# A change to a kernel

A Trainium2 kernel in Tile for eight cores. Each change is traced through the code before it is run; then its result is given, and at the end why.

## The inputs

From the reference program:

~~~python
D_MODEL = 1024
BATCH = 1
SEQ = 512
DEPTH = 1
HEAD_DIM = 64
ATTN_SCALE = HEAD_DIM ** -0.5
QBLK = 128
A_HEADS = 8
A_LATENT = 128
IDX_HEADS = 8
IDX_DIM = 64
IDX_SCALE = (IDX_HEADS * IDX_DIM) ** -0.5
TOPK_MAX = 256
B_HEADS = 4
C_GROUPS = ((128, 1), (512, 4), (2048, 16))
C_HEADS_PER_GROUP = 4
C_HEADS = C_HEADS_PER_GROUP * len(C_GROUPS)
N_BUCKETS = 32
MAX_DISTANCE = 2048
N_BIAS_HEADS = A_HEADS + B_HEADS + C_HEADS
D_FF = -(-8 * D_MODEL // (3 * 256)) * 256
N_BRANCH = 3
IN_SPLITS = (A_HEADS * HEAD_DIM, A_LATENT, IDX_HEADS * IDX_DIM, IDX_DIM, IDX_HEADS,
             B_HEADS * 2 * HEAD_DIM, B_HEADS * 2 * HEAD_DIM, B_HEADS * 2 * HEAD_DIM,
             C_HEADS * HEAD_DIM, C_HEADS * HEAD_DIM, C_HEADS * HEAD_DIM,
             D_MODEL, D_MODEL, D_MODEL)
IN_WIDTH = sum(IN_SPLITS)
EPS = 1e-6
kernel_name = 'hybrid_dsa_diff_dilated_gated_block'
_drawn_inputs = setup_float32
def setup_float32(seed: int = 0) -> dict:
    key = jax.random.key(0)
    ks = jax.random.split(key, 24)
    f32 = jnp.float32
    nrm = lambda k, shape, s: jax.random.normal(k, shape, f32) * s
    gain = lambda k, shape: 1.0 + 0.02 * jax.random.normal(k, shape, f32)
    L, D = DEPTH, D_MODEL
    return {
        'x': nrm(ks[0], (BATCH, SEQ, D), 1.0),
        'c': nrm(ks[1], (BATCH, D), 1.0),
        'w_ada': nrm(ks[2], (L, D, 6 * D), D ** -0.5),
        'b_ada': nrm(ks[3], (L, 6 * D), 0.02),
        'g_norm1': gain(ks[4], (L, D)),
        'w_in': nrm(ks[5], (L, D, IN_WIDTH), D ** -0.5),
        'w_uk': nrm(ks[6], (L, A_HEADS, HEAD_DIM, A_LATENT), HEAD_DIM ** -0.5),
        'w_uv': nrm(ks[7], (L, A_HEADS, A_LATENT, HEAD_DIM), A_LATENT ** -0.5),
        'g_kv': gain(ks[8], (L, A_LATENT)),
        'lam_q1': nrm(ks[9], (L, HEAD_DIM), 0.1),
        'lam_k1': nrm(ks[10], (L, HEAD_DIM), 0.1),
        'lam_q2': nrm(ks[11], (L, HEAD_DIM), 0.1),
        'lam_k2': nrm(ks[12], (L, HEAD_DIM), 0.1),
        'g_subln': gain(ks[13], (L, 2 * HEAD_DIM)),
        'w_branch_a': nrm(ks[14], (L, A_HEADS * HEAD_DIM, D), (A_HEADS * HEAD_DIM) ** -0.5),
        'w_branch_b': nrm(ks[15], (L, B_HEADS * 2 * HEAD_DIM, D), (B_HEADS * 2 * HEAD_DIM) ** -0.5),
        'w_branch_c': nrm(ks[16], (L, C_HEADS_PER_GROUP * HEAD_DIM, D), (C_HEADS_PER_GROUP * HEAD_DIM) ** -0.5),
        'w_out': nrm(ks[17], (L, D, D), D ** -0.5),
        'g_norm2': gain(ks[18], (L, D)),
        'w_gate_up': nrm(ks[19], (L, D, 2 * D_FF), D ** -0.5),
        'w_down': nrm(ks[20], (L, D_FF, D), D_FF ** -0.5),
        'rel_bias': nrm(ks[21], (N_BUCKETS, N_BIAS_HEADS), 0.5),
        'g_final': gain(ks[22], (D,)),
    }
def setup_float32(seed=0):
    import zlib
    import numpy as np
    out = dict(_drawn_inputs(seed))
    spreads = {}
    factors = {'g_norm1': 4.097,
     'g_kv': 8.0,
     'lam_q1': 22.987,
     'lam_k1': 34.566,
     'lam_k2': 40.128,
     'g_subln': 28.778,
     'g_norm2': 4.641,
     'g_final': 8.138,
     'lam_q2': 8.0}
    for name, (base, spread) in spreads.items():
        noise = np.random.default_rng([zlib.crc32(name.encode()), seed]).standard_normal(out[name].shape)
        drawn = base * np.exp(spread * noise) if base else spread * noise
        out[name] = __import__('jax').numpy.asarray(drawn.astype(out[name].dtype))
    for name, factor in factors.items():
        out[name] = (out[name] * factor).astype(out[name].dtype)
    return out
def setup_inputs():
    return {k: jnp.asarray(v).astype(jnp.bfloat16) for k, v in setup_float32(0).items()}
~~~

## The kernel

This version passes the check below.

~~~python
import math
import numpy as np
import ml_dtypes
from concourse import mybir
import concourse.bass as bass
F32, BF, FH = mybir.dt.float32, mybir.dt.bfloat16, mybir.dt.float16
ACTF = mybir.ActivationFunctionType
ALU = mybir.AluOpType
RG = [list(range(8))]
NEG = -30000.0
EPS = 1e-6
def input_shard_spec():
    return {}
def _bucket(d):
    n = np.maximum(d, 0)
    nf = np.maximum(n, 1).astype(np.float32)
    lg = 16 + (np.log(nf / np.float32(16)) / np.float32(math.log(128)) * 16).astype(np.int32)
    return np.where(n < 16, n, np.minimum(lg, 31))
def _tables():
    oh = np.zeros((8, 33, 2560), np.float32)
    sm = np.zeros((8, 128, 256), np.float32)
    for r in range(8):
        y = np.arange(1024)
        d = 511 + r - y
        cols = []
        cols.append((d, d >= 0))
        cols.append((d, (d >= 0) & (d <= 128)))
        for g in range(2):
            dd = 4 * (126 + r // 4 - np.arange(256))
            ok = (dd >= 0) if g == 0 else (dd >= 0) & (dd % 16 == 0)
            cols.append((dd, ok))
        d = np.concatenate([c[0] for c in cols])
        ok = np.concatenate([c[1] for c in cols])
        b = np.where(ok, _bucket(d), 32)
        oh[r, b, np.arange(2560)] = 1.0
        p = np.arange(128)
        tq = 8 * (p % 64) + r
        f = (p // 64)[:, None] * 256 + np.arange(256)[None]
        sm[r] = np.where(f <= tq[:, None], -f * 1e-30, -1e30)
    cst = np.zeros((128, 448), np.float32)
    cst[:, :128] = np.eye(128)
    cst[:, 128:192] = np.concatenate([np.eye(64), np.eye(64)])
    for q in range(128):
        cst[63 - q % 64, 192 + q] = 1.0
        cst[16 * (q // 16) + 15 - q % 16, 320 + q] = 1.0
    return oh.astype(ml_dtypes.bfloat16), sm, cst.astype(ml_dtypes.bfloat16)
def kernel(tc, ins, outs):
    nc = tc.nc
    V, A, T, G, S = nc.vector, nc.scalar, nc.tensor, nc.gpsimd, nc.sync
    oh_np, sm_np, cst_np = _tables()
    oh_d = nc.inline_tensor(oh_np.reshape(8 * 33, 2560), name="ohtab")
    sm_d = nc.inline_tensor(sm_np.reshape(8 * 128, 256), name="smtab")
    cst_d = nc.inline_tensor(cst_np, name="csttab")
    LN = nc.dram_tensor("lines_nat", [16, 1024], BF)
    LG = nc.dram_tensor("lines_g", [2, 4, 256], BF)
    with tc.sbuf_pool(name="cst", bufs=1) as cp, tc.sbuf_pool(name="wk", bufs=2) as wk, tc.psum_pool(name="ps", bufs=1) as pp:
        SHARE = dict(junk="wo", jva="wbr", jvb="wgu", xtt="s1", yo="s1", hT="s3", h2="s3", wa2="s4", yrr="s4", oh="s5", wd="s5",
                     lin="s6", x1="s6", wa1="s7", acts="s7", qa="s8", bqo="s9", mg0="s9", bko="s10", mg1="s10",
                     cqo="s11", mg2="s11", cko="s12", sq2="s12", vud="s13", h2o="s13", ckd="s14",
                     xo="s16", xr="s16", wg1="s17", x2="s17", w1="s18", xTo="s18", zo="s19", of="s19",
                     vo="s20", sqf="s20", sm="s21", olT="s21")
        def sb(shape, dt, name):
            return cp.tile(shape, dt, name=name, tag=SHARE.get(name, name))
        def ps(name, dt=F32, n=512, tag="mm"):
            return pp.tile([128, n], dt, name=name, tag=tag, bufs={"mm": 4, "pt": 2, "acc": 2}[tag])
        def mm(out, l, r, start=True, stop=True):
            i = T.matmul(out, lhsT=l, rhs=r, start=start, stop=stop, skip_group_check=True)
            if pin[0]:
                tc.keep_in_program_order(i)
        pin = [False]
        def busy(l, r, n):
            w = ps("bz", tag="acc")
            for _ in range(n):
                mm(w[:], l, r)
        _ev = [0]
        def evac(out, in_, scale=None, eng=None):
            _ev[0] ^= 1
            e = eng or (A if _ev[0] else V)
            if e is A:
                if scale is None:
                    A.copy(out, in_)
                else:
                    A.mul(out, in_, scale)
            else:
                if scale is None:
                    V.tensor_copy(out, in_)
                else:
                    V.tensor_scalar_mul(out, in_, scale)
        def tau(t):
            return t[:].rearrange("p (s i) -> p s i", s=8)
        def tau_ps(ap):
            return ap.rearrange("p (i s) -> p s i", s=8)
        n_ag = [0]
        def bcast(pairs):
            outs_ = [p[0] for p in pairs]
            n_ag[0] += 1
            with tc.collective(replica_groups=RG, shared_outs=outs_, sems=len(pairs), stream=n_ag[0]) as cc:
                incs = []
                for k, (o, i, pat, kind) in enumerate(pairs):
                    kw = {"repeat": pat} if kind == "g" else {"rearrange": pat}
                    if "ii" in pat:
                        kw["sizes"] = {"j": 4, "ii": 16}
                    incs.append(cc.remote_dma_broadcast_einops(o, i, remote_sem=cc.sems[k], **kw))
                for k, (o, i, pat, kind) in enumerate(pairs):
                    cc.wait_inc(cc.sems[k], incs[k], acquire=[o])
        def gate(dst, src, eng=None):
            if eng is A:
                A.copy(dst, src)
            else:
                V.tensor_copy(dst, src)
        def ld(**kw):
            tc.keep_in_program_order(S.dma_start(**kw))
        w_in = ins["w_in"][0].rearrange("(k p) n -> p k n", p=128)
        w_ada = ins["w_ada"][0].rearrange("(k p) n -> p k n", p=128)
        rows = sb([81, 128], BF, "rows")
        ld(out=rows[0:8, :], in_=ins["c"][:, :].rearrange("o (k p) -> (o k) p", p=128))
        cst = sb([128, 448], BF, "cst")
        ld(out=cst[:], in_=cst_d[:, :])
        xtt = sb([128, 4, 1024], BF, "xtt")
        xt = [xtt[:, a, :] for a in range(4)]
        xv = ins["x"][0].rearrange("(i s) d -> s i d", s=8)
        for a in range(4):
            if a == 2:
                pid = nc.partition_id()
                wa1 = sb([128, 8, 256], BF, "wa1")
                ld(out=wa1[:], in_=w_ada[:, :, bass.ds(pid * 256, 256)])
            ld(out=xt[a], in_=ins["x"][0, 128 * a:128 * a + 128, :])
        ld(out=rows[8:56, :], in_=ins["b_ada"][:, :].rearrange("o (k p) -> (o k) p", p=128))
        ld(out=rows[56:64, :], in_=ins["g_norm1"][:, :].rearrange("o (k p) -> (o k) p", p=128))
        ld(out=rows[64:72, :], in_=ins["g_norm2"][:, :].rearrange("o (k p) -> (o k) p", p=128))
        ld(out=rows[72:80, :], in_=ins["g_final"][:].rearrange("(k p) -> k p", p=128))
        ld(out=rows[80:81, :], in_=ins["g_subln"][:, :])
        w1 = sb([128, 8, 200], BF, "w1")
        ld(out=w1[:, :, 0:128], in_=w_in[:, :, 512:640])
        ld(out=w1[:, :, 128:200], in_=w_in[:, :, 1152:1224])
        tab = sb([33, 24], BF, "tab")
        G.memset(tab[32:33, :], NEG)
        G.dma_start(out=tab[0:32, :], in_=ins["rel_bias"][:, :])
        oh = sb([33, 2560], BF, "oh")
        G.dma_start(out=oh[:], in_=oh_d[bass.ds(pid * 33, 33), :])
        sm = sb([128, 256], F32, "sm")
        G.dma_start(out=sm[:], in_=sm_d[bass.ds(pid * 128, 128), :])
        gkv = sb([64, 128], BF, "gkv")
        G.dma_start(out=gkv[:], in_=ins["g_kv"][:, :].broadcast_to([64, 128]))
        warm = sb([128, 1], F32, "warm")
        V.memset(warm[:], 0.0)
        A.activation(warm[:], warm[:], ACTF.Exp)
        idb = cst[:, 0:128]
        fb = cst[:, 192:320]
        fa = cst[:, 320:448]
        onesb = sb([128, 128], BF, "onesb")
        V.memset(onesb[:], 1.0 / 128)
        onesk = sb([128, 128], BF, "onesk")
        V.memset(onesk[:], 1.0 / 1024)
        idh = sb([128, 192], FH, "idh")
        V.tensor_copy(idh[:], cst[:, 0:192])
        idH = idh[:, 0:128]
        epst = sb([128, 1], F32, "epst")
        V.memset(epst[:], EPS)
        mh = sb([128, 4], F32, "mh")
        V.memset(mh[:], -0.5)
        def rpow(out, in_, eps=None):
            A.activation(out, in_, ACTF.Abs_reciprocal_sqrt, bias=epst[0:out.shape[0], :])
        one1 = sb([128, 1], F32, "one1")
        V.memset(one1[:], 1.0)
        def preload(f, src):
            return A.activation(warm[0:1], src, f, scale=0.0, bias=one1[0:1])
        def mod_mm(w, n, name):
            pm = ps("pm" + name, tag="acc")
            for q in range(n):
                for k in range(8):
                    mm(pm[:, q:q + 1], w[:, k, q * 128:q * 128 + 128], cact[:, k:k + 1], k == 0, k == 7)
            ml = sb([128, n], F32, "ml" + name)
            V.tensor_scalar_mul(ml[:], pm[:, 0:n], 0.5)
            return ml
        def mod_ag(ml, n, name):
            mo = sb([128, 8, n], F32, "mo" + name)
            bcast([(mo[:], ml[:], "R p f -> S p R f", "g")])
            return mo
        with tc.high_priority():
            pvt = ps("pvt", BF, 512, "pt")
            T.transpose(pvt[:, 0:8], rows[0:8, :], idb[0:8, 0:8])
            ct = sb([128, 8], F32, "ct")
            V.tensor_copy(ct[:], pvt[:, 0:8])
            cth = sb([128, 8], F32, "cth")
            A.activation(cth[:], ct[:], ACTF.Tanh, scale=0.5)
            cact = sb([128, 8], FH, "cact")
            V.scalar_tensor_tensor(out=cact[:], in0=cth[:], scalar=1.0, in1=ct[:], op0=ALU.add, op1=ALU.mult)
            ml1 = mod_mm(wa1, 2, "a")
            wg1 = sb([128, 8, 128], BF, "wg1")
            gate(wg1[0:1, 0, 0:1], ml1[0:1, 0:1])
            gate(wg1[0:1, 0, 64:65], ml1[0:1, 0:1])
            mo1 = mod_ag(ml1, 2, "a")
        tc.keep_in_program_order(preload(ACTF.Abs_reciprocal_sqrt, cth[0:1, 0:1]))
        busy(onesk[:], wa1[:, 0:2, :].rearrange("p k n -> p (k n)"), 6)
        ld(out=wg1[:, :, 0:64], in_=w_in[:, :, bass.ds(pid * 64, 64)])
        ld(out=wg1[:, :, 64:128], in_=w_in[:, :, bass.ds(pid * 64 + 640, 64)])
        wg3 = sb([128, 8, 128], BF, "wg3")
        ld(out=wg3[:, :, 0:64], in_=w_in[:, :, bass.ds(pid * 64 + 1224, 64)])
        ld(out=wg3[:, :, 64:128], in_=w_in[:, :, bass.ds(pid * 64 + 1736, 64)])
        wv = sb([128, 8, 160], BF, "wv")
        ld(out=wv[:, :, 0:64], in_=w_in[:, :, bass.ds(pid * 64 + 2248, 64)])
        for q, g in enumerate((0, 1, 2)):
            ld(out=wv[:, :, 64 + 32 * q:96 + 32 * q], in_=w_in[:, :, bass.ds(pid * 32 + 4296 + 256 * g, 32)])
        wg4 = sb([128, 8, 192], BF, "wg4")
        for t, base in enumerate((2760, 3528)):
            for q, g in enumerate((1, 2, 0)):
                ld(out=wg4[:, :, 96 * t + 32 * q:96 * t + 32 * q + 32],
                            in_=w_in[:, :, bass.ds(pid * 32 + base + 256 * g, 32)])
        wuk = sb([64, 8, 128], BF, "wuk")
        ld(out=wuk[:], in_=ins["w_uk"][0].rearrange("h d c -> d h c"))
        pvt2 = ps("pvt2", BF, 512, "pt")
        T.transpose(pvt2[:, 0:81], rows[:], idb[0:81, 0:81])
        vt = sb([128, 81], F32, "vt")
        V.tensor_copy(vt[:], pvt2[:, 0:81])
        ss = sb([128, 4], F32, "ss")
        rx = sb([128, 4], F32, "rx")
        junk = sb([128, 1024], FH, "junk")
        jv = [sb([128, 1024], FH, "jva"), sb([128, 1024], FH, "jvb")]
        dgx = sb([128, 4, 128], FH, "dgx")
        for a in range(4):
            if a % 2 == 0:
                tc.keep_in_program_order(A.activation(junk[:], xt[a], ACTF.Square, scale=1.0 / 32, accum_out=ss[:, a:a + 1]))
            else:
                j2 = jv[a // 2]
                V.tensor_tensor_reduce(out=j2[:], in0=xt[a], in1=xt[a], scale=1.0 / 1024, scalar=0.0, op0=ALU.mult, op1=ALU.add, accum_out=ss[:, a:a + 1])
            rpow(rx[:, a:a + 1], ss[:, a:a + 1])
            V.tensor_scalar_mul(dgx[:, a, :], idH, rx[:, a:a + 1])
        mod1 = sb([128, 16], F32, "mod1")
        V.tensor_add(mod1[:], mo1[:].rearrange("p r f -> p (r f)"), vt[:, 8:24])
        a1 = sb([128, 8], F32, "a1")
        V.scalar_tensor_tensor(out=a1[:], in0=mod1[:, 8:16], scalar=1.0, in1=vt[:, 56:64], op0=ALU.add, op1=ALU.mult)
        hT = sb([128, 8, 512], FH, "hT")
        for k in range(8):
            pt = ps("pt", tag=("mm" if k % 2 else ("pt" if k < 4 else "acc")))
            for a in range(4):
                mm(pt[:, a * 128:a * 128 + 128], xt[a][:, k * 128:k * 128 + 128], dgx[:, a, :])
            if k % 3 == 0:
                A.activation(hT[:, k, :], pt[:], ACTF.Identity, bias=mod1[:, k:k + 1], scale=a1[:, k:k + 1])
            else:
                V.tensor_scalar(out=hT[:, k, :], in0=pt[:], scalar1=a1[:, k:k + 1], scalar2=mod1[:, k:k + 1], op0=ALU.mult, op1=ALU.add)
        hTo = sb([128, 8, 64], FH, "hTo")
        V.tensor_copy(hTo[:], hT[:, :, bass.DynSlice(pid, 64, step=8)])
        po = ps("po", tag="acc")
        for k in range(8):
            mm(po[64:128, 200:264], w1[:, k, 128:192], hTo[:, k, :], k == 0, k == 7)
        kxo = sb([128, 64], FH, "kxo")
        V.tensor_copy(kxo[64:128, :], po[64:128, 200:264])
        pg = ps("pg1")
        for k in range(8):
            mm(pg[:], wg1[:, k, :], hT[:, k, :], k == 0, k == 7)
        qa = sb([128, 512], FH, "qa")
        A.copy(tau(qa)[:, 0:4], tau_ps(pg[:])[:, 0:4])
        V.tensor_copy(tau(qa)[:, 4:8], tau_ps(pg[:])[:, 4:8])
        rq = sb([128, 8, 64], FH, "rq")
        ikx = sb([128, 8, 64], FH, "ikx")
        bcast([(rq[:], qa[:], "R p (S i) -> S p R i", "a"),
               (ikx[64:128], kxo[64:128, :], "R p i -> S p R i", "g")])
        for k in range(8):
            mm(po[0:64, 0:200], hTo[:, k, :], w1[:, k, :], k == 0, k == 7)
        for k in range(8):
            mm(po[64:128, 192:200], hTo[:, k, :], w1[:, k, 192:200], k == 0, k == 7)
        iws = sb([128, 4], F32, "iws")
        pow4 = po[:, 192:200].rearrange("p (a b) -> p a b", b=2)
        for h2 in range(2):
            V.tensor_scalar_mul(iws[64 * h2:64 * h2 + 64, :], pow4[64 * h2:64 * h2 + 64, :, h2], 512 ** -0.5)
        wsel = sb([128, 4, 64], FH, "wsel")
        for p in range(4):
            V.tensor_scalar_mul(wsel[:, p, :], idh[:, 128:192], iws[:, p:p + 1])
        skv = sb([64, 1], F32, "skv")
        rkv = sb([64, 1], F32, "rkv")
        junk2 = sb([64, 128], F32, "junk2")
        A.activation(junk2[:], po[0:64, 0:128], ACTF.Square, scale=128 ** -0.5, accum_out=skv[:])
        rpow(rkv[:], skv[:])
        kvo = sb([64, 128], FH, "kvo")
        V.scalar_tensor_tensor(out=kvo[:], in0=po[0:64, 0:128], scalar=rkv[:], in1=gkv[:], op0=ALU.mult, op1=ALU.mult)
        ptk = ps("ptk", FH, 512, "pt")
        T.transpose(ptk[:, 0:64], kvo[:], idH[0:64, 0:64])
        kvxo = sb([128, 64], FH, "kvxo")
        A.copy(kvxo[:], ptk[:, 0:64])
        kvx = sb([128, 8, 64], FH, "kvx")
        kvn = sb([128, 4, 128], FH, "kvn")
        def nat(ap, n):
            return ap[:, :, 0:n // 8].rearrange("p s i -> p i s")
        wz = sb([128, 8, 3, 128], BF, "wz")
        gate(wz[0:1, 0, 0, 0:1], qa[0:1, 0:1], A)
        for b in range(3):
            ld(out=wz[:, :, b, :], in_=w_in[:, :, bass.ds(pid * 128 + 5064 + 1024 * b, 128)])
        lin = sb([12, 2560], BF, "lin")
        for q in range(2):
            pl = ps("pl")
            mm(pl[0:12, :], tab[:, 0:12], oh[:, q * 512:q * 512 + 512])
            evac(lin[0:12, q * 512:q * 512 + 512], pl[0:12, :])
        for q in range(2):
            pl = ps("pl")
            mm(pl[0:4, :], tab[:, 12:16], oh[:, 1024 + q * 512:1536 + q * 512])
            evac(lin[0:4, 1024 + q * 512:1536 + q * 512], pl[0:4, :])
        pl = ps("pl")
        for g in range(2):
            mm(pl[0:4, 256 * g:256 * g + 256], tab[:, 16 + 4 * g:20 + 4 * g], oh[:, 2048 + 256 * g:2304 + 256 * g])
        evac(lin[0:4, 2048:2560], pl[0:4, :])
        ld(out=LN[0:12, :], in_=lin[0:12, 0:1024])
        ld(out=LN[12:16, :], in_=lin[0:4, 1024:2048])
        ld(out=LG[:].rearrange("g h f -> h g f"), in_=lin[0:4, 2048:2560].rearrange("h (g f) -> h g f", g=2))
        bBC = sb([128, 8, 512], BF, "bBC")
        V.memset(bBC[64:128], 0.0)
        ld(out=bBC[0:64], in_=bass.AP(tensor=LN, offset=1024 * 8 + 7, ap=[[8, 64], [1024, 8], [1, 512]]))
        bG = sb([128, 8, 128], BF, "bG")
        V.memset(bG[64:128], 0.0)
        ld(out=bG[0:64], in_=bass.AP(tensor=LG, offset=0, ap=[[2, 64], [256, 8], [1, 128]]))
        bA = sb([128, 512], BF, "bA")
        for h in range(8):
            ld(out=bA[16 * h:16 * h + 16, :], in_=bass.AP(tensor=LN, offset=1024 * h + 7, ap=[[8, 16], [1, 512]]))
        lamv = sb([128, 4, 64], BF, "lamv")
        for k, n in enumerate(("lam_q1", "lam_k1", "lam_q2", "lam_k2")):
            ld(out=lamv[:, k, :], in_=ins[n][:, :].broadcast_to([128, 64]))
        xo = sb([64, 1024], BF, "xo")
        ld(out=xo[:], in_=xv[bass.ds(pid, 1)].rearrange("o i d -> (o i) d"))
        wuv = sb([128, 8, 64], BF, "wuv")
        ld(out=wuv[:], in_=ins["w_uv"][0].rearrange("h c e -> c h e"))
        pg = ps("pg3")
        for k in range(8):
            mm(pg[:], wg3[:, k, :], hT[:, k, :], k == 0, k == 7)
        bqo = sb([64, 512], FH, "bqo")
        bko = sb([64, 512], FH, "bko")
        evac(tau(bqo), tau_ps(pg[0:64, :]), 0.125, eng=A)
        evac(bko[:], pg[64:128, :], eng=A)
        pss = ps("pss", tag="acc")
        for hp in range(4):
            pi = ps("pi", tag=("mm" if hp % 2 else "pt"))
            for h2 in range(2):
                mm(pi[64 * h2:64 * h2 + 64, :], rq[64:128, 2 * hp + h2, :], nat(ikx[64:128], 512))
            rl = wk.tile([128, 512], FH, name="rl", tag="rl")
            if hp % 2 == 0:
                A.activation(rl[:], pi[:], ACTF.Relu)
            else:
                V.tensor_scalar_max(rl[:], pi[:], 0.0)
            for half in range(2):
                mm(pss[64 * half:64 * half + 64, 0:256], wsel[:, hp, :], rl[:, half * 256:half * 256 + 256], hp == 0, hp == 3)
        sc = sb([128, 256], F32, "sc")
        V.tensor_add(sc[:], pss[:, 0:256], sm[:])
        top = sb([128, 128], F32, "top")
        scw = [sb([128, 256], F32, f"scw{k}") for k in range(2)]
        cur = sc
        for it in range(16):
            V.max(out=top[:, 8 * it:8 * it + 8], in_=cur[:])
            if it < 15:
                nxt = scw[it % 2]
                V.match_replace(out=nxt[:], in_to_replace=top[:, 8 * it:8 * it + 8], in_values=cur[:], imm_value=-3e38)
                cur = nxt
        topb = sb([64, 128], F32, "topb")
        V.tensor_copy(topb[:], top[64:128, :])
        mrg = sb([64, 128], F32, "mrg")
        V.tensor_max(mrg[:], top[0:64, :], topb[:, ::-1])
        thr = sb([128, 1], F32, "thr")
        V.tensor_reduce(out=thr[0:64, :], in_=mrg[:], axis=mybir.AxisListType.X, op=ALU.min)
        V.tensor_copy(thr[64:128, :], thr[0:64, :])
        mk = sb([128, 256], BF, "mk")
        V.tensor_scalar(out=mk[:], in0=sc[:], scalar1=thr[:], scalar2=NEG, op0=ALU.is_lt, op1=ALU.mult)
        pv = ps("pv")
        for j in range(4):
            for k in range(8):
                mm(pv[:, 96 * j:96 * j + 96], hT[:, k, 128 * j:128 * j + 128], wv[:, k, 0:96], k == 0, k == 7)
        vo = sb([128, 4, 64], FH, "vo")
        vco = sb([128, 4, 32], FH, "vco")
        pv3 = pv[:, 0:384].rearrange("p (j e) -> p j e", j=4)
        A.copy(vo[:], pv3[:, :, 0:64])
        A.copy(vco[:], pv3[:, :, 64:96])
        bq = sb([64, 8, 64], FH, "bq")
        kk = sb([96, 8, 512], FH, "kk")
        bk = kk[0:64]
        va = sb([128, 4, 8, 64], FH, "va")
        vc = sb([128, 4, 8, 32], FH, "vc")
        bcast([(bq[:], bqo[:], "R p (S i) -> S p R i", "a"),
               (bk, bko[:], "R p t -> S p R t", "g"),
               (va[:], vo[:], "R p j e -> S p j R e", "g"),
               (vc[:], vco[:], "R p j e -> S p j R e", "g"),
               (kvx[:], kvxo[:], "R p i -> S p R i", "g"),
               (kvn[:], kvo[:], "R (j ii) c -> S (ii R) j c", "g")])
        pgq = ps("pg4q")
        for k in range(8):
            mm(pgq[0:96, :], wg4[:, k, 0:96], hT[:, k, :], k == 0, k == 7)
        cqo = sb([96, 512], FH, "cqo")
        evac(tau(cqo), tau_ps(pgq[0:96, :]), 0.125, eng=A)
        pgk = ps("pg4k")
        for k in range(8):
            mm(pgk[0:96, :], wg4[:, k, 96:192], hT[:, k, :], k == 0, k == 7)
        cko = sb([96, 512], FH, "cko")
        evac(cko[64:96, :], pgk[64:96, :], eng=A)
        ckd = sb([64, 8, 128], FH, "ckd")
        for w in range(2):
            evac(ckd[:, 4 * w:4 * w + 4, :], pgk[0:64, :].rearrange("p (m u) -> p u m", u=4), eng=A)
        pu = ps("pu")
        for u in range(4):
            for k in range(8):
                mm(pu[:, 64 * u:64 * u + 64], hT[:, k, u::4], wv[:, k, 96:160], k == 0, k == 7)
        vud = sb([128, 8, 2, 32], FH, "vud")
        for w in range(2):
            evac(vud[:, 4 * w:4 * w + 4, :].rearrange("p u g e -> p (u g e)"), pu[:, 0:256], eng=A)
        cq = sb([96, 8, 64], FH, "cq")
        ck1 = sb([96, 8, 128], FH, "ck1")
        G.memset(ck1[64:96], 0.0)
        cqz = sb([96, 3, 8, 64], FH, "cqz")
        G.memset(cqz[:], 0.0)
        vu = sb([128, 2, 8, 32], FH, "vu")
        bcast([(cq[:], cqo[:], "R p (S i) -> S p R i", "a"),
               (kk[64:96], cko[64:96, :], "R p t -> S p R t", "g"),
               (ck1[0:64], ckd[:], "R p S t -> S p R t", "a"),
               (vu[:], vud[:], "R p S g e -> S p g R e", "a")])
        for g in range(3):
            V.tensor_copy(cqz[32 * g:32 * g + 32, g], cq[32 * g:32 * g + 32])
        wba = sb([128, 10, 1024], BF, "wbr")
        gate(wba[0:1, 4, 0:1], vud[0:1, 0, 0, 0:1], A)
        ld(out=wba[:, 4:8, :], in_=ins["w_branch_b"][0].rearrange("(k p) n -> p k n", p=128))
        ld(out=wba[:, 8:10, :], in_=ins["w_branch_c"][0].rearrange("(k p) n -> p k n", p=128))
        wa2 = sb([128, 8, 512], BF, "wa2")
        ld(out=wa2[:], in_=w_ada[:, :, bass.ds(pid * 512 + 2048, 512)])
        ld(out=wba[:, 0:4, :], in_=ins["w_branch_a"][0].rearrange("(k p) n -> p k n", p=128))
        wo = sb([128, 8, 1024], BF, "wo")
        w_out = ins["w_out"][0].rearrange("(k p) n -> p k n", p=128)
        for q in range(2):
            ld(out=wo[:, 4 * q:4 * q + 4, :], in_=w_out[:, 4 * q:4 * q + 4, :])
        wgu = sb([128, 8, 2, 352], BF, "wgu")
        w_gu = ins["w_gate_up"][0].rearrange("(k p) n -> p k n", p=128)
        wd = sb([128, 3, 1024], BF, "wd")
        zo = sb([128, 8, 3, 64], FH, "zo")
        def z_proj(b):
            pz = ps("pz")
            for k in range(8):
                mm(pz[:], wz[:, k, b, :], hT[:, k, :], k == 0, k == 7)
            A.activation(zo[:, :, b, :], tau_ps(pz[:]), ACTF.Tanh, scale=0.5)
        lj = sb([128, 64], F32, "lj")
        ls = sb([128, 2], F32, "ls")
        for k in range(2):
            V.tensor_tensor_reduce(out=lj[:], in0=lamv[:, 2 * k, :], in1=lamv[:, 2 * k + 1, :], scale=1.0, scalar=0.0, op0=ALU.mult, op1=ALU.add, accum_out=ls[:, k:k + 1])
        le = sb([128, 2], F32, "le")
        tc.keep_in_program_order(A.activation(le[:], ls[:], ACTF.Exp))
        nlam = sb([128, 1], F32, "nlam")
        V.tensor_sub(nlam[:], le[:, 1:2], le[:, 0:1])
        V.tensor_scalar_add(nlam[:], nlam[:], -(0.8 - 0.6))
        s0 = sb([128, 1], F32, "s0")
        V.scalar_tensor_tensor(out=s0[:], in0=le[:, 0:1], scalar=1.0, in1=le[:, 1:2], op0=ALU.add, op1=ALU.add)
        V.reciprocal(s0[:], s0[:])
        lamw = sb([128, 1], F32, "lamw")
        V.tensor_copy(lamw[0:64], s0[0:64])
        V.tensor_mul(lamw[64:128], nlam[64:128], s0[64:128])
        epsb = sb([128, 1], F32, "epsb")
        V.tensor_scalar(out=epsb[:], in0=s0[:], scalar1=s0[:], scalar2=EPS, op0=ALU.mult, op1=ALU.mult)
        gsl = sb([128, 1], F32, "gsl")
        V.tensor_scalar_mul(gsl[:], vt[:, 80:81], 1.0 - (0.8 - 0.6))
        reps = sb([128, 2, 4, 128], BF, "reps")
        for half in range(2):
            for j in range(4):
                G.tensor_copy(reps[:, half, j, :].rearrange("p (h i) -> p h i", h=8),
                              idb[:, None, 64 * half + 16 * j:64 * half + 16 * j + 16].broadcast_to([128, 8, 16]))
        oT = sb([128, 10, 64], FH, "oT")
        obT = ps("obT", tag="acc")
        ql = sb([128, 4, 8, 16], FH, "ql")
        olT = sb([128, 8, 4, 16], FH, "olT")
        def soft(parts, n, mult=None):
            mx = wk.tile([128, 2], F32, name="mx", tag="mx", bufs=4)
            for q, (pap, o, w) in enumerate(parts):
                V.tensor_reduce(out=mx[:, q:q + 1], in_=pap, axis=mybir.AxisListType.X, op=ALU.max, negate=True)
            if len(parts) == 2:
                V.tensor_tensor(out=mx[:, 0:1], in0=mx[:, 0:1], in1=mx[:, 1:2], op=ALU.min)
            P = wk.tile([128, 768], FH, name="P", tag="P", bufs=3)
            sm_ = wk.tile([128, 2], F32, name="sme", tag="sme", bufs=4)
            for q, (pap, o, w) in enumerate(parts):
                A.activation(P[:, o:o + w], pap, ACTF.Exp, bias=mx[:, 0:1], accum_out=sm_[:, q:q + 1])
            if len(parts) == 2:
                V.tensor_add(sm_[:, 0:1], sm_[:, 0:1], sm_[:, 1:2])
            dg = wk.tile([128, 128], FH, name="dg", tag="dg", bufs=3)
            rs = wk.tile([128, 1], F32, name="rs", tag="rs", bufs=4)
            V.reciprocal(rs[:], sm_[:, 0:1])
            if mult is None:
                V.tensor_scalar_mul(dg[:], idH, rs[:])
            else:
                V.tensor_scalar(out=dg[:], in0=idH, scalar1=rs[:], scalar2=mult, op0=ALU.mult, op1=ALU.mult)
            return P, dg
        def ptr(P, dg, nb, engs):
            PT = wk.tile([128, 6, 128], FH, name="PT", tag="PT", bufs=3)
            for q, b0 in enumerate(range(0, nb, 4)):
                w = min(4, nb - b0)
                pT = ps("pT", tag="pt")
                for b in range(w):
                    mm(pT[:, b * 128:b * 128 + 128], P[:, (b0 + b) * 128:(b0 + b) * 128 + 128], dg[:])
                evac(PT[:, b0:b0 + w, :].rearrange("p a b -> p (a b)"), pT[:, 0:128 * w], eng=engs[q])
            return PT
        def b_logits(h):
            pb = ps("pb")
            mm(pb[:], fb[0:64], bBC[0:64, h, :], True, False)
            for m in range(2):
                mm(pb[64 * m:64 * m + 64, :], bq[:, 2 * h + m, :], bk[:, 2 * h + m, :], False, m == 1)
            return [(pb[:], 0, 512)], 512, lamw[:]
        def b_out(h, PT):
            for m in range(2):
                for b in range(4):
                    mm(obT[:, 64 * h:64 * h + 64], va[:, b, 2 * h:2 * h + 2, :].rearrange("p r e -> p (r e)"), PT[:, b, 64 * m:64 * m + 64],
                       m == 0 and b == 0, m == 1 and b == 3)
        def b_norm1():
            sqb = sb([128, 256], BF, "sqb")
            A.activation(sqb[:], obT[:, 0:256], ACTF.Square)
            pbs = ps("pbs", tag="pt")
            for hh in range(4):
                mm(pbs[0:64, hh:hh + 1], sqb[:, 64 * hh:64 * hh + 64], onesb[:, 0:1])
            bs = sb([64, 4], F32, "bs")
            V.tensor_scalar(out=bs[:], in0=pbs[0:64, 0:4], scalar1=epsb[0:64], scalar2=None, op0=ALU.add)
            rb = sb([64, 4], F32, "rb")
            G.tensor_tensor(out=rb[:], in0=bs[:], in1=mh[0:64, 0:4], op=ALU.pow)
            dgb = sb([64, 4, 64], F32, "dgb")
            for hh in range(4):
                V.tensor_scalar_mul(dgb[:, hh, :], cst[0:64, 0:64], rb[:, hh:hh + 1])
            o64 = sb([64, 128], F32, "o64")
            V.memset(o64[:], 1.0)
            return dgb, o64
        def b_norm2(dgb, o64):
            prb = ps("prb", tag="pt")
            mm(prb[:, 0:256], o64[:], dgb[:].rearrange("p h q -> p (h q)"))
            V.tensor_scalar_mul(oT[:, 4:8, :].rearrange("p a b -> p (a b)"), obT[:, 0:256], gsl[:])
            V.tensor_mul(oT[:, 4:8, :].rearrange("p a b -> p (a b)"), oT[:, 4:8, :].rearrange("p a b -> p (a b)"), prb[:, 0:256])
        def c_logits(hp):
            pc0 = ps("pc0")
            pc1 = ps("pc1")
            for h2 in range(2):
                hh = 2 * hp + h2
                r0 = 64 * h2
                mm(pc0[r0:r0 + 64, :], fb[:, 0:64], bBC[:, 4 + hh, :], True, False)
                for d in range(2):
                    R = 2 * hh + d
                    mm(pc0[r0:r0 + 64, :], cqz[:, 2, R, :], kk[:, R, :], False, d == 1)
                for g in range(2):
                    mm(pc1[r0:r0 + 64, 128 * g:128 * g + 128], fb[:, 0:64], bG[:, 4 * g + hh, :], True, False)
                    for d in range(2):
                        R = 2 * hh + d
                        mm(pc1[r0:r0 + 64, 128 * g:128 * g + 128], cqz[:, g, R, :], ck1[:, R, :], False, d == 1)
            return [(pc0[:], 0, 512), (pc1[:, 0:256], 512, 256)], 768, None
        def c_out(hp, PT):
            poc = ps("poc", tag="acc")
            for h2 in range(2):
                hh = 2 * hp + h2
                for b in range(6):
                    vv = (vc[:, b, 2 * hh:2 * hh + 2, :] if b < 4 else vu[:, b - 4, 2 * hh:2 * hh + 2, :]).rearrange("p a b -> p (a b)")
                    mm(poc[64 * h2:64 * h2 + 64, 0:64], vv, PT[:, b, 64 * h2:64 * h2 + 64], b == 0, b == 5)
            evac(oT[:, 8 + hp, :], poc[:, 0:64], eng=A)
        def a_logits(j):
            if j == 3:
                pq = ps("pq", tag="pt")
                for h in range(8):
                    mm(pq[:, 64 * h:64 * h + 64], wuk[:, h, :], rq[0:64, h, :])
                A.mul(ql[:], pq[:].rearrange("c (h j i) -> c j h i", h=8, j=4), 0.125)
            n = 128 * (j + 1)
            pa = ps("pa")
            mm(pa[:, 0:n], fa, bA[:, 128 * (3 - j):512], True, False)
            mm(pa[:, 0:n], ql[:, j].rearrange("c h i -> c (h i)"), nat(kvx, n), False, False)
            return [(pa[:, 0:n], 0, n)], n, None, j
        def a_mask(pa, n, j):
            n0 = min(n, 256)
            mm(pa[:, 0:n0], reps[:, 0, j, :], mk[:, 0:n0], False, j < 2)
            if n > 256:
                mm(pa[:, 256:n], reps[:, 1, j, :], mk[:, 0:n - 256], False, True)
        def a_out(j, PT):
            pol = ps("pol", tag="acc")
            for b in range(j + 1):
                mm(pol[:, 0:128], kvn[:, b, :], PT[:, b, :], b == 0, b == j)
            evac(olT[:, :, j, :], pol[:, 0:128].rearrange("c (h i) -> c h i", h=8))
        mgs = {}
        def branch(b):
            k0, k1 = ((0, 4), (4, 8), (8, 10))[b]
            pbr = ps("pbr")
            for dt in range(8):
                for k in range(k0, k1):
                    mm(pbr[:, 64 * dt:64 * dt + 64], wba[:, k, dt * 128:dt * 128 + 128], oT[:, k, :], k == k0, k == k1 - 1)
            mg = sb([128, 512], FH, f"mg{b}")
            V.scalar_tensor_tensor(out=mg[:].rearrange("p (r i) -> p r i", r=8), in0=zr[:, :, b, :], scalar=1.0,
                                   in1=pbr[:].rearrange("p (r i) -> p r i", r=8), op0=ALU.add, op1=ALU.mult)
            mgs[b] = mg
        units = [(b_logits, b_out, h) for h in range(4)] + [(c_logits, c_out, hp) for hp in range(2)] + [(a_logits, a_out, j) for j in (3, 2, 1, 0)]
        st = {}
        nu = len(units)
        pin[0] = True
        eng = {6: [V], 7: [A], 8: [V], 9: [A]}
        for s_ in range(nu + 3):
            if s_ in (1, 2, 3):
                z_proj(s_ - 1)
            if s_ == 5:
                zr = sb([128, 8, 3, 64], FH, "zr")
                bcast([(zr[:], zo[:], "R p S b i -> S p R b i", "a")])
            if s_ == 4:
                ml2 = mod_mm(wa2, 4, "b")
                mo2 = mod_ag(ml2, 4, "b")
            if s_ == 6:
                gate(wgu[0:1, 0, 0, 0:1], zo[0:1, 0, 0, 0:1])
                for t in range(2):
                    ld(out=wgu[:, :, t, :], in_=w_gu[:, :, bass.ds(pid * 352 + 2816 * t, 352)])
                for q in range(3):
                    m = 128 if q < 2 else 96
                    ld(out=wd[0:m, q, :], in_=ins["w_down"][0, bass.ds(pid * 352 + 128 * q, m), :])
            if s_ == 7:
                mod2 = sb([128, 32], F32, "mod2")
                V.tensor_add(mod2[:], mo2[:].rearrange("p r f -> p (r f)"), vt[:, 24:56])
                gt1 = sb([128, 8], F32, "gt1")
                V.tensor_scalar_mul(gt1[:], mod2[:, 0:8], 0.5)
                a2 = sb([128, 8], F32, "a2")
                V.scalar_tensor_tensor(out=a2[:], in0=mod2[:, 16:24], scalar=1.0, in1=vt[:, 64:72], op0=ALU.add, op1=ALU.mult)
                gt2 = sb([128, 8], F32, "gt2")
                V.tensor_scalar_mul(gt2[:], mod2[:, 24:32], 0.5)
                xTo = sb([128, 8, 64], F32, "xTo")
                px = ps("px", BF, 512, "pt")
                for k in range(8):
                    T.transpose(px[:, 64 * k:64 * k + 64], xo[:, k * 128:k * 128 + 128], idb[0:64, 0:64])
                V.tensor_copy(xTo[:].rearrange("p k i -> p (k i)"), px[:])
            if s_ == 8:
                bn = b_norm1()
            if s_ == 10:
                b_norm2(*bn)
            if s_ == 11:
                branch(2)
            if s_ == 12:
                branch(1)
                V.tensor_add(mgs[1][:], mgs[1][:], mgs[2][:])
            if s_ >= 3:
                units[s_ - 3][1](units[s_ - 3][2], st[s_ - 3])
            if s_ < nu:
                st[s_] = units[s_][0](units[s_][2])
            if 2 <= s_ < nu + 2:
                u = s_ - 2
                st[u] = ptr(*st[u], (4, 4, 4, 4, 6, 6, 4, 3, 2, 1)[u], eng.get(u, [A, A]))
            if 1 <= s_ <= nu:
                parts, n, mult = st[s_ - 1][:3]
                if len(st[s_ - 1]) == 4:
                    a_mask(parts[0][0], n, st[s_ - 1][3])
                st[s_ - 1] = soft(parts, n, mult)
        pin[0] = False
        poa = ps("poa", tag="acc")
        for h in range(8):
            mm(poa[64 * (h % 2):64 * (h % 2) + 64, 64 * (h // 2):64 * (h // 2) + 64], wuv[:, h, :], olT[:, h, :, :].rearrange("c j i -> c (j i)"))
        evac(oT[:, 0:4, :].rearrange("p a b -> p (a b)"), poa[:, 0:256])
        preload(ACTF.Abs_reciprocal_sqrt, olT[0:1, 0, 0, 0:1])
        branch(0)
        V.tensor_add(mgs[0][:], mgs[0][:], mgs[1][:])
        mgv = mgs[0][:].rearrange("p (k i) -> p k i", k=8)
        x1 = sb([128, 8, 64], F32, "x1")
        def resid(out, p, dts, g, base):
            for q, dt in enumerate(dts):
                V.scalar_tensor_tensor(out=out[:, dt, :], in0=p[:, 64 * q:64 * q + 64], scalar=g[:, dt:dt + 1], in1=base[:, dt, :], op0=ALU.mult, op1=ALU.add)
        def rstd_bc(x, nm):
            sq = sb([128, 8, 64], BF, "sq" + nm)
            pst = ps("pst", tag="acc")
            for q in range(2):
                A.activation(sq[:, 4 * q:4 * q + 4], x[:, 4 * q:4 * q + 4], ACTF.Square)
                for k in range(4 * q, 4 * q + 4):
                    mm(pst[:, 0:64], onesk[:], sq[:, k, :], k == 0, k == 7)
            pr = ps("pr", tag="acc")
            rpow(pr[:, 0:64], pst[:, 0:64])
            if nm == "2":
                preload(ACTF.Tanh, pr[0:1, 0:1])
            return pr
        for q in range(2):
            px1 = ps("px1")
            for dt in range(4 * q, 4 * q + 4):
                for k in range(8):
                    mm(px1[:, 64 * (dt % 4):64 * (dt % 4) + 64], wo[:, k, dt * 128:dt * 128 + 128], mgv[:, k, :], k == 0, k == 7)
            resid(x1, px1, range(4 * q, 4 * q + 4), gt1, xTo)
        pb = rstd_bc(x1, "2")
        xr = sb([128, 8, 64], F32, "xr")
        V.tensor_tensor(out=xr[:], in0=x1[:], in1=pb[:, None, 0:64].broadcast_to([128, 8, 64]), op=ALU.mult)
        h2o = sb([128, 8, 64], FH, "h2o")
        for k in range(8):
            if k % 3 == 1:
                A.activation(h2o[:, k, :], xr[:, k, :], ACTF.Identity, bias=mod2[:, 8 + k:9 + k], scale=a2[:, k:k + 1])
            else:
                V.tensor_scalar(out=h2o[:, k, :], in0=xr[:, k, :], scalar1=a2[:, k:k + 1], scalar2=mod2[:, 8 + k:9 + k], op0=ALU.mult, op1=ALU.add)
        h2 = sb([128, 8, 8, 64], FH, "h2")
        busy(onesk[:], h2o[:].rearrange("p k i -> p (k i)"), 12)
        bcast([(h2[:], h2o[:], "R p k i -> S p R k i", "g")])
        acts = sb([128, 3, 512], BF, "acts")
        for ft in range(3):
            m = 128 if ft < 2 else 96
            pgt = ps("pgt")
            put = ps("put")
            for t, pt_ in ((0, pgt), (1, put)):
                for k in range(8):
                    mm(pt_[0:m, :], wgu[:, k, t, 128 * ft:128 * ft + m], h2[:, :, k, :], k == 0, k == 7)
            th = wk.tile([128, 768], FH, name="th", tag="P", bufs=3)[:, 0:512]
            A.activation(th[0:m, :], pgt[0:m, :], ACTF.Tanh, scale=0.5)
            tg = wk.tile([128, 512], F32, name="tg", tag="lg", bufs=2)
            V.scalar_tensor_tensor(out=tg[0:m, :], in0=th[0:m, :], scalar=1.0, in1=pgt[0:m, :], op0=ALU.add, op1=ALU.mult)
            V.tensor_mul(acts[0:m, ft, :], tg[0:m, :], put[0:m, :])
        preload(ACTF.Abs_reciprocal_sqrt, acts[0:1, 2, 0:1])
        yo = sb([128, 2, 8, 4, 64], BF, "yo")
        yrr = sb([128, 2, 8, 4, 64], BF, "yrr")
        for q in range(2):
            for d4 in range(4):
                dt = 4 * q + d4
                py = ps("py")
                for ft in range(3):
                    m = 128 if ft < 2 else 96
                    mm(py[:], wd[0:m, ft, dt * 128:dt * 128 + 128], acts[0:m, ft, :], ft == 0, ft == 2)
                evac(yo[:, q, :, d4, :], py[:].rearrange("p (s i) -> p s i", s=8))
            bcast([(yrr[:, q], yo[:, q], "R p S d i -> S p R d i", "a")])
        x2 = sb([128, 8, 64], F32, "x2")
        for q in range(2):
            pys = ps("pys", tag="pt")
            for R in range(8):
                mm(pys[:, 0:256], idb, yrr[:, q, R].rearrange("p d i -> p (d i)"), R == 0, R == 7)
            resid(x2, pys, range(4 * q, 4 * q + 4), gt2, x1)
        pb = rstd_bc(x2, "f")
        of = sb([128, 8, 64], BF, "of")
        for k in range(8):
            V.scalar_tensor_tensor(out=of[:, (k % 4) * 2 + k // 4, :], in0=x2[:, k, :], scalar=vt[:, 72 + k:73 + k], in1=pb[:, 0:64], op0=ALU.mult, op1=ALU.mult)
        pf = ps("pf", BF, 512, "pt")
        for a in range(4):
            T.transpose(pf[:, 128 * a:128 * a + 128], of[:, 2 * a:2 * a + 2, :].rearrange("p u i -> p (u i)"), idb)
        fo = sb([128, 512], BF, "fo")
        V.tensor_copy(fo[:], pf[:])
        fin = sb([128, 8, 512], BF, "fin")
        bcast([(fin[:], fo[:], "R p f -> S p R f", "g")])
        ov = outs[0][0].rearrange("(i r) (u c) -> u i r c", r=8, u=2)
        S.dma_start(out=ov[0], in_=fin[0:64])
        A.dma_start(out=ov[1], in_=fin[64:128])
~~~

## The check

Each version is built for the chip and then run in the instruction-level simulator with its race detector on. The run must end, and the outputs must be finite and agree with the reference within bounds. A version can fail by a data race, a semaphore race, a deadlock, NaN or inf, wrong values, a read of memory that it has not written, or a refusal by the build. The simulator fills memory that was never written with NaN and refuses most reads of bytes that still belong to an earlier tile. Tile gives a tile its slot at its first write; tiles of one tag take their slots in the order in which the code first writes them, while other ready work may be reordered; a deadlock over slots is found when the kernel is built.

## Change 1, to the kernel above

~~~diff
--- before.py
+++ after.py
@@ -142,6 +142,9 @@
         G.dma_start(out=sm[:], in_=sm_d[bass.ds(pid * 128, 128), :])
         gkv = sb([64, 128], BF, "gkv")
         G.dma_start(out=gkv[:], in_=ins["g_kv"][:, :].broadcast_to([64, 128]))
+        lamv = sb([128, 4, 64], BF, "lamv")
+        for k, n in enumerate(("lam_q1", "lam_k1", "lam_q2", "lam_k2")):
+            G.dma_start(out=lamv[:, k, :], in_=ins[n][:, :].broadcast_to([128, 64]))
         warm = sb([128, 1], F32, "warm")
         V.memset(warm[:], 0.0)
         A.activation(warm[:], warm[:], ACTF.Exp)
@@ -198,17 +201,8 @@
         wg3 = sb([128, 8, 128], BF, "wg3")
         ld(out=wg3[:, :, 0:64], in_=w_in[:, :, bass.ds(pid * 64 + 1224, 64)])
         ld(out=wg3[:, :, 64:128], in_=w_in[:, :, bass.ds(pid * 64 + 1736, 64)])
+        qa = sb([128, 512], FH, "qa")
         wv = sb([128, 8, 160], BF, "wv")
-        ld(out=wv[:, :, 0:64], in_=w_in[:, :, bass.ds(pid * 64 + 2248, 64)])
-        for q, g in enumerate((0, 1, 2)):
-            ld(out=wv[:, :, 64 + 32 * q:96 + 32 * q], in_=w_in[:, :, bass.ds(pid * 32 + 4296 + 256 * g, 32)])
-        wg4 = sb([128, 8, 192], BF, "wg4")
-        for t, base in enumerate((2760, 3528)):
-            for q, g in enumerate((1, 2, 0)):
-                ld(out=wg4[:, :, 96 * t + 32 * q:96 * t + 32 * q + 32],
-                            in_=w_in[:, :, bass.ds(pid * 32 + base + 256 * g, 32)])
-        wuk = sb([64, 8, 128], BF, "wuk")
-        ld(out=wuk[:], in_=ins["w_uk"][0].rearrange("h d c -> d h c"))
         pvt2 = ps("pvt2", BF, 512, "pt")
         T.transpose(pvt2[:, 0:81], rows[:], idb[0:81, 0:81])
         vt = sb([128, 81], F32, "vt")
@@ -235,7 +229,7 @@
             pt = ps("pt", tag=("mm" if k % 2 else ("pt" if k < 4 else "acc")))
             for a in range(4):
                 mm(pt[:, a * 128:a * 128 + 128], xt[a][:, k * 128:k * 128 + 128], dgx[:, a, :])
-            if k % 3 == 0:
+            if k % 2 == 0:
                 A.activation(hT[:, k, :], pt[:], ACTF.Identity, bias=mod1[:, k:k + 1], scale=a1[:, k:k + 1])
             else:
                 V.tensor_scalar(out=hT[:, k, :], in0=pt[:], scalar1=a1[:, k:k + 1], scalar2=mod1[:, k:k + 1], op0=ALU.mult, op1=ALU.add)
@@ -249,7 +243,6 @@
         pg = ps("pg1")
         for k in range(8):
             mm(pg[:], wg1[:, k, :], hT[:, k, :], k == 0, k == 7)
-        qa = sb([128, 512], FH, "qa")
         A.copy(tau(qa)[:, 0:4], tau_ps(pg[:])[:, 0:4])
         V.tensor_copy(tau(qa)[:, 4:8], tau_ps(pg[:])[:, 4:8])
         rq = sb([128, 8, 64], FH, "rq")
@@ -282,8 +275,22 @@
         kvn = sb([128, 4, 128], FH, "kvn")
         def nat(ap, n):
             return ap[:, :, 0:n // 8].rearrange("p s i -> p i s")
+        lj = sb([128, 64], F32, "lj")
+        ls = sb([128, 2], F32, "ls")
+        for k in range(2):
+            tc.keep_in_program_order(V.tensor_tensor_reduce(out=lj[:], in0=lamv[:, 2 * k, :], in1=lamv[:, 2 * k + 1, :], scale=1.0, scalar=0.0, op0=ALU.mult, op1=ALU.add, accum_out=ls[:, k:k + 1]))
+        gate(wv[0:1, 0, 0:1], qa[0:1, 0:1], A)
+        ld(out=wv[:, :, 0:64], in_=w_in[:, :, bass.ds(pid * 64 + 2248, 64)])
+        for q, g in enumerate((0, 1, 2)):
+            ld(out=wv[:, :, 64 + 32 * q:96 + 32 * q], in_=w_in[:, :, bass.ds(pid * 32 + 4296 + 256 * g, 32)])
+        wg4 = sb([128, 8, 192], BF, "wg4")
+        for t, base in enumerate((2760, 3528)):
+            for q, g in enumerate((1, 2, 0)):
+                ld(out=wg4[:, :, 96 * t + 32 * q:96 * t + 32 * q + 32],
+                            in_=w_in[:, :, bass.ds(pid * 32 + base + 256 * g, 32)])
+        wuk = sb([64, 8, 128], BF, "wuk")
+        ld(out=wuk[:], in_=ins["w_uk"][0].rearrange("h d c -> d h c"))
         wz = sb([128, 8, 3, 128], BF, "wz")
-        gate(wz[0:1, 0, 0, 0:1], qa[0:1, 0:1], A)
         for b in range(3):
             ld(out=wz[:, :, b, :], in_=w_in[:, :, bass.ds(pid * 128 + 5064 + 1024 * b, 128)])
         lin = sb([12, 2560], BF, "lin")
@@ -311,9 +318,6 @@
         bA = sb([128, 512], BF, "bA")
         for h in range(8):
             ld(out=bA[16 * h:16 * h + 16, :], in_=bass.AP(tensor=LN, offset=1024 * h + 7, ap=[[8, 16], [1, 512]]))
-        lamv = sb([128, 4, 64], BF, "lamv")
-        for k, n in enumerate(("lam_q1", "lam_k1", "lam_q2", "lam_k2")):
-            ld(out=lamv[:, k, :], in_=ins[n][:, :].broadcast_to([128, 64]))
         xo = sb([64, 1024], BF, "xo")
         ld(out=xo[:], in_=xv[bass.ds(pid, 1)].rearrange("o i d -> (o i) d"))
         wuv = sb([128, 8, 64], BF, "wuv")
@@ -323,20 +327,21 @@
             mm(pg[:], wg3[:, k, :], hT[:, k, :], k == 0, k == 7)
         bqo = sb([64, 512], FH, "bqo")
         bko = sb([64, 512], FH, "bko")
-        evac(tau(bqo), tau_ps(pg[0:64, :]), 0.125, eng=A)
-        evac(bko[:], pg[64:128, :], eng=A)
         pss = ps("pss", tag="acc")
+        pis, rls = [], []
         for hp in range(4):
             pi = ps("pi", tag=("mm" if hp % 2 else "pt"))
             for h2 in range(2):
                 mm(pi[64 * h2:64 * h2 + 64, :], rq[64:128, 2 * hp + h2, :], nat(ikx[64:128], 512))
-            rl = wk.tile([128, 512], FH, name="rl", tag="rl")
-            if hp % 2 == 0:
+            rl = wk.tile([128, 512], FH, name="rl", tag="rl", bufs=4)
+            if hp in (0, 2):
                 A.activation(rl[:], pi[:], ACTF.Relu)
             else:
                 V.tensor_scalar_max(rl[:], pi[:], 0.0)
+            rls.append(rl)
+        for hp in range(4):
             for half in range(2):
-                mm(pss[64 * half:64 * half + 64, 0:256], wsel[:, hp, :], rl[:, half * 256:half * 256 + 256], hp == 0, hp == 3)
+                mm(pss[64 * half:64 * half + 64, 0:256], wsel[:, hp, :], rls[hp][:, half * 256:half * 256 + 256], hp == 0, hp == 3)
         sc = sb([128, 256], F32, "sc")
         V.tensor_add(sc[:], pss[:, 0:256], sm[:])
         top = sb([128, 128], F32, "top")
@@ -357,6 +362,8 @@
         V.tensor_copy(thr[64:128, :], thr[0:64, :])
         mk = sb([128, 256], BF, "mk")
         V.tensor_scalar(out=mk[:], in0=sc[:], scalar1=thr[:], scalar2=NEG, op0=ALU.is_lt, op1=ALU.mult)
+        evac(tau(bqo), tau_ps(pg[0:64, :]), 0.125, eng=A)
+        evac(bko[:], pg[64:128, :], eng=A)
         pv = ps("pv")
         for j in range(4):
             for k in range(8):
@@ -429,10 +436,6 @@
             for k in range(8):
                 mm(pz[:], wz[:, k, b, :], hT[:, k, :], k == 0, k == 7)
             A.activation(zo[:, :, b, :], tau_ps(pz[:]), ACTF.Tanh, scale=0.5)
-        lj = sb([128, 64], F32, "lj")
-        ls = sb([128, 2], F32, "ls")
-        for k in range(2):
-            V.tensor_tensor_reduce(out=lj[:], in0=lamv[:, 2 * k, :], in1=lamv[:, 2 * k + 1, :], scale=1.0, scalar=0.0, op0=ALU.mult, op1=ALU.add, accum_out=ls[:, k:k + 1])
         le = sb([128, 2], F32, "le")
         tc.keep_in_program_order(A.activation(le[:], ls[:], ACTF.Exp))
         nlam = sb([128, 1], F32, "nlam")
@@ -596,25 +599,18 @@
                     m = 128 if q < 2 else 96
                     ld(out=wd[0:m, q, :], in_=ins["w_down"][0, bass.ds(pid * 352 + 128 * q, m), :])
             if s_ == 7:
-                mod2 = sb([128, 32], F32, "mod2")
-                V.tensor_add(mod2[:], mo2[:].rearrange("p r f -> p (r f)"), vt[:, 24:56])
-                gt1 = sb([128, 8], F32, "gt1")
-                V.tensor_scalar_mul(gt1[:], mod2[:, 0:8], 0.5)
-                a2 = sb([128, 8], F32, "a2")
-                V.scalar_tensor_tensor(out=a2[:], in0=mod2[:, 16:24], scalar=1.0, in1=vt[:, 64:72], op0=ALU.add, op1=ALU.mult)
-                gt2 = sb([128, 8], F32, "gt2")
-                V.tensor_scalar_mul(gt2[:], mod2[:, 24:32], 0.5)
                 xTo = sb([128, 8, 64], F32, "xTo")
                 px = ps("px", BF, 512, "pt")
                 for k in range(8):
                     T.transpose(px[:, 64 * k:64 * k + 64], xo[:, k * 128:k * 128 + 128], idb[0:64, 0:64])
                 V.tensor_copy(xTo[:].rearrange("p k i -> p (k i)"), px[:])
-            if s_ == 8:
+            if s_ == 7:
                 bn = b_norm1()
-            if s_ == 10:
+            if s_ == 9:
                 b_norm2(*bn)
             if s_ == 11:
                 branch(2)
+                busy(onesk[:], wba[:, 0, 0:512], 3)
             if s_ == 12:
                 branch(1)
                 V.tensor_add(mgs[1][:], mgs[1][:], mgs[2][:])
@@ -630,6 +626,14 @@
                 if len(st[s_ - 1]) == 4:
                     a_mask(parts[0][0], n, st[s_ - 1][3])
                 st[s_ - 1] = soft(parts, n, mult)
+        mod2 = sb([128, 32], F32, "mod2")
+        tc.keep_in_program_order(V.tensor_add(mod2[:], mo2[:].rearrange("p r f -> p (r f)"), vt[:, 24:56]))
+        gt1 = sb([128, 8], F32, "gt1")
+        V.tensor_scalar_mul(gt1[:], mod2[:, 0:8], 0.5)
+        a2 = sb([128, 8], F32, "a2")
+        V.scalar_tensor_tensor(out=a2[:], in0=mod2[:, 16:24], scalar=1.0, in1=vt[:, 64:72], op0=ALU.add, op1=ALU.mult)
+        gt2 = sb([128, 8], F32, "gt2")
+        V.tensor_scalar_mul(gt2[:], mod2[:, 24:32], 0.5)
         pin[0] = False
         poa = ps("poa", tag="acc")
         for h in range(8):
@@ -637,6 +641,7 @@
         evac(oT[:, 0:4, :].rearrange("p a b -> p (a b)"), poa[:, 0:256])
         preload(ACTF.Abs_reciprocal_sqrt, olT[0:1, 0, 0, 0:1])
         branch(0)
+        busy(onesk[:], wba[:, 0, 0:512], 5)
         V.tensor_add(mgs[0][:], mgs[0][:], mgs[1][:])
         mgv = mgs[0][:].rearrange("p (k i) -> p k i", k=8)
         x1 = sb([128, 8, 64], F32, "x1")
~~~

### Trace

1. The hunks, in order.
 - The `lamv` tile and its four loads move from the `ld` queue to `G.dma_start`, right after `gkv`.
 - `qa`'s tile() call moves ahead of `wv`. The `wv`, `wg4` and `wuk` loads move down.
 - The `hT` evacuation split goes from `k % 3` to `k % 2` (PSUM tags mm, pt, acc).
 - `lj`/`ls` move up with a program-order pin. A gate on `wv` replaces the gate on `wz`.
 - The `bqo`/`bko` evacuations move past the top-k. The score loop splits in two, and tag `rl` goes from the pool's 2 buffers to 4.
 - The `mod2` group moves to after the unit loop. `b_norm1` goes from 8 to 7 and `b_norm2` from 10 to 9.
 - Two `busy` calls read `wba[:, 0, 0:512]` into an acc tile.

2. `lamv`. Is it written under that name before it is read? `G.dma_start(out=lamv[:, k, :], ...)` fills k = 0..3, all 128 partitions, and `lj` reads `lamv[:, 2 * k, :]` and `2 * k + 1` further down. Both ends are BF, so no cast is involved. `lamv` is absent from SHARE and so has its own slot. Tile orders the DMA before the read.

3. `gate(wv[0:1, 0, 0:1], qa[0:1, 0:1], A)`. Who writes that byte of `qa`? `A.copy(tau(qa)[:, 0:4], ...)` covers flat columns 0..255, which includes column 0, and it stands above the gate. The `wv` loads then overwrite the gate's element as a tracked write after write. Could the sync queue be stuck behind it? `qa` needs `wg1` and `hT`, and their loads (`wg1`, `xtt`) come earlier on the queue than `wv`. No load needed for `qa` is behind the gate, so there is no cycle. `wz` has its own tag and does not depend on a gate for its slot. `pv`, `pgq` and `pu`, which read `wv` and `wg4`, come below the new loads, and so does `wuk`'s reader in `a_logits(3)`.

4. `hT`. k = 0, 2, 4, 6 now go to ScalarE and 1, 3, 5, 7 to VectorE. Both forms compute `a1*pt + mod1` on the same tile. Every `hT[:, k, :]` is written exactly once, so values hold.

5. The score loop. Does splitting it exhaust slots? `pi` takes pt at hp 0 and 2, and mm at 1 and 3. `pg3` still holds one mm slot, so mm has `pg3`, `pi`(1), `pi`(3) and one more for `pv`: four of four. Each `pi` is released by its relu alone, and no relu waits for `pss`. `rls[0..3]` are alive together, so four slots are needed and `bufs=4` supplies four. Accumulation into `pss` keeps `hp == 0` as start and `hp == 3` as stop. The two halves write partitions 0..63 and 64..127, which are different quadrants, so their bits do not interfere. `pg` is still `pg3` at the late `evac(tau(bqo), ...)`, since the next names are `pv` and `pgq`. Ordering is sound.

6. What does `bufs=4` cost? `rl` is `[128, 512]` FH, 1024 bytes per partition, so tag `rl` goes from 2048 to 4096 bytes. The heavy SHARE map suggests a tight budget, so it is added up, each tile rounded up to 32 bytes.
 - Shared tags: wo 16384, wbr 20480, wgu 11264, s1 8192, s3 8192, s4 8192, s5 6144 (`wd`), s6 5120 (`lin`), s7 4096, s8 to s13 6 × 1024 = 6144, s14 2048, s16 2048, s17 2048, s18 3200 (`w1`), s19 3072, s20 1024, s21 1024. Sum 108672.
 - Unshared, up to `wuk`: rows 256, cst 896, tab 64, gkv 256, warm 32, onesb and onesk 512, idh 384, six small tiles 192, ml/mo a 96, wg3 2048, wv 2560, wg4 3072, wuk 2048. Sum 12416.
 - `vt` to `kvn`: vt 352, ss and rx 64, dgx 1024, mod1 and a1 96, hTo 1024, kxo 128, rq and ikx 2048, iws and wsel 544, skv and rkv 64, junk2 512, kvo and kvxo 384, kvx and kvn 2048. Running 20704.
 - wz 6144, bBC 8192, bG 2048, bA 1024, lamv 512, wuv 1024: 39648. The top-k tiles (sc, top, scw, topb, mrg, thr, mk) 5152: 44800. vco 256, bq 1024, kk 8192, va 4096, vc 2048: 60416. cq, ck1, cqz, vu 7168: 67584.
 - lj and the lambda scalars 480, reps 2048, oT 1280, ql 1024, b_norm tiles 2112, zr 3072, ml/mo b 160, mod2 group 224: 77984. fo 1024 and fin 8192: 87200.
 - The wk pool now: rl 4096, mx, sme and rs 384, P 4608, dg 768, PT 4608, lg 4096. Sum 18560.

7. Total: 108672 + 87200 + 18560 = 214432 bytes. The Trainium skill's page on SBUF gives 224 KiB active less a 16 KiB descriptor scratch, about 208 KiB, which is 212992 bytes. The total is 1440 over. Without the `rl` growth it is 212384, 608 under, which agrees with the earlier version building. Does rounding decide it? Leaving all small tiles unrounded saves about 850 bytes, giving about 213580, still some 580 over. The moved tiles change nothing in the sum, and no tag shrinks. The page calls the limit approximate, so a little doubt stays.

8. `b_norm1` at 7. Is `obT` complete? `b_out(3)` runs at `s_ = 6`, since `s_ - 3 = 3`. Step 7 comes after it. `pbs` and `px` both use pt; `px` is drained by VectorE without needing `pbs`. `b_norm2` at 9 takes `dgb` from 7 and its `prb` on pt has no reader that waits on later work. `oT[:, 4:8]` is ready before `branch(1)` at 12.

9. The acc tag. `obT` releases after step 9; until then `poc` at steps 7 and 8 uses the other slot. The `busy` tile at 11 sits between `pol` tiles, with bank 2048 bytes and output 512 fp32. `onesk` and `wba` are both BF, and `wba[:, 0:4]` is loaded by the third `wbr` transfer. The result is unread, and the tile costs a slot.

10. `mod2`. All readers, `resid` with `gt1` and `gt2`, and `h2o` with `a2`, come after the loop; `mo2` is made at `s_ == 4`. Closed by those positions.

11. Weighing: dataflow, PSUM slots and gates all close. The one thing standing is the per-partition space, pushed past 208 KiB by `rl`'s two extra buffers. That is settled at allocation, before anything runs, so the forecast is a refusal by the build for lack of space. The remaining chance of passing lies in the exact usable size.

Verdict before the run: the build refuses it (chance of passing: 30 in 100).

### Result

The version was refused by the build.

~~~text
ValueError: Not enough space for pool "wk" with 18.125 kb per partition, max_allocated=0 in MemoryType.SB. There was 16.5625 kb per partition left
Pool allocated at kernel.py:56
~~~

## Trying a fix

Steps 6 and 7 found this. The message's 18.125 kb for pool "wk" is step 6's 18560 bytes; 16.5625 kb, or 16960 bytes, was left, so 1600 are missing. A third `rl` buffer alone would still be 576 over. Four tiles are needed, so two borrow slots of tag `P`, idle until `soft`.

~~~diff
--- before.py
+++ after.py
@@ -334,5 +334,5 @@
             for h2 in range(2):
                 mm(pi[64 * h2:64 * h2 + 64, :], rq[64:128, 2 * hp + h2, :], nat(ikx[64:128], 512))
-            rl = wk.tile([128, 512], FH, name="rl", tag="rl", bufs=4)
+            rl = wk.tile([128, 512], FH, name="rl", tag="rl" if hp < 2 else "P", bufs=2 if hp < 2 else 3)
             if hp in (0, 2):
                 A.activation(rl[:], pi[:], ACTF.Relu)
~~~

Tag `rl` returns to 2048 bytes and `P` keeps three slots of 1536, so "wk" needs 16512 bytes of the 16960 left. All four relu results still live together. The `pss` matmuls release the borrowed slots without waiting for any `P` tile of `soft`, so no slot cycle appears. The remaining risk is a fault in the moved gates, norms or evacuations that the space refusal hid; steps 3, 5, 8 and 9 found none. Chance of passing: 86 in 100.

The patched version passed the check.

The run confirms that "wk" fits again once `rl` falls back to two slots; the patched version was not run on a chip. In the cause, "Four tiles are needed" is too strong: with two slots the third relu would wait only for the `pss` matmuls of `hp` 0. The patch cures the fault for the check and keeps the four results alive together. In exchange, `soft` can use two of its `P` slots only after those matmuls. No run tested the moved hunks singly.

## Why change 1 failed

The deciding rule is that a pool's slots, summed over its tags, must fit in what the other allocations leave per partition. It comes from the message. The slot sizes come from the code, each tile rounded up to 32 bytes. Before the change the pool's default `bufs=2` protected these lines: "wk" asked for 16512 bytes and fitted with 448 to spare. The moved tiles keep their tags and sizes, so they leave the sum alone.

On a chip. The build refuses this version, so no program exists and nothing reaches a chip.

The trace in hindsight. The forecast was right. Steps 6 and 7 decided it, and the `wk` sum of step 6 is exact.

False in step 7: "The total is 1440 over"; the message gives 1600. Also false there: "608 under"; the earlier pool had 448 bytes left. A recount of the `cst` tiles gives the trace's 195872 again, so 160 bytes are unexplained by the printed code: either further allocation or a usable size slightly below 212992. Step 7 rested on the page's approximate limit, and the result settles that doubt.

The dataflow closures of steps 2 to 5 and 8 to 10 hold against the printed lines, and the patched version keeps those lines apart from the tag and buffer count of `rl`. One clause of step 5 is too strong: "so four slots are needed". The `pss` matmuls of `hp` 0 wait for nothing later, so four slots allow overlap, and the printed code shows no deadlock without them.

To carry over. When a change raises `bufs` on a tag, or enlarges a tag's largest tile, in a kernel whose SBUF is nearly full, add up that whole pool in bytes and compare it with what the other pool leaves. Here 2048 bytes of growth met only 448 bytes of slack.
